# A change to a kernel

A Trainium2 kernel in raw Bass for eight cores. Each change is traced through the code before it is run; then its result is given, and at the end why.

## The inputs

From the reference program:

~~~python
D_MODEL = 1024
BATCH = 4
SEQ = 8192
DEPTH = 1
CHUNK = 64
MIX_WIDTH = D_MODEL
CONV_WIDTH = MIX_WIDTH // 2
CONV_GROUPS = 8
CONV_K = 3
GMLP_WIDTH = MIX_WIDTH - CONV_WIDTH
GMLP_HEADS = 8
GMLP_HEAD_DIM = GMLP_WIDTH // GMLP_HEADS
GMLP_BLOCK = 128
D_FF = 4 * D_MODEL
IN_PROJ = 3 * CONV_WIDTH + 2 * GMLP_WIDTH
EPS = 1e-6
kernel_name = "hybrid_conv_gmlp_parallel_block"
def setup_inputs(seed: int = 0) -> dict:
    key = jax.random.key(seed)
    ks = jax.random.split(key, 16)
    f32 = jnp.float32
    nrm = lambda k, shape, scale: (jax.random.normal(k, shape, f32) * scale)
    return {
        "x": jax.random.normal(ks[0], (BATCH, SEQ, D_MODEL), f32),
        "norm1_g": 1.0 + nrm(ks[1], (DEPTH, D_MODEL), 0.02),
        "w_in": nrm(ks[2], (DEPTH, D_MODEL, IN_PROJ), D_MODEL ** -0.5),
        "conv_w": nrm(ks[3], (DEPTH, CONV_WIDTH, CONV_K), CONV_K ** -0.5),
        "gmlp_ln_g": 1.0 + nrm(ks[4], (DEPTH, GMLP_WIDTH), 0.02),
        "gmlp_ln_b": nrm(ks[5], (DEPTH, GMLP_WIDTH), 0.02),
        "gmlp_ws": nrm(ks[6], (DEPTH, GMLP_HEADS, GMLP_BLOCK, GMLP_BLOCK), GMLP_BLOCK ** -0.5),
        "gmlp_bs": 1.0 + nrm(ks[7], (DEPTH, GMLP_HEADS, GMLP_BLOCK), 0.02),
        "out_norm_conv_g": 1.0 + nrm(ks[8], (DEPTH, CONV_WIDTH), 0.02),
        "out_norm_gmlp_g": 1.0 + nrm(ks[9], (DEPTH, GMLP_WIDTH), 0.02),
        "w_out": nrm(ks[10], (DEPTH, MIX_WIDTH, D_MODEL), MIX_WIDTH ** -0.5),
        "norm2_g": 1.0 + nrm(ks[11], (DEPTH, D_MODEL), 0.02),
        "w_up": nrm(ks[12], (DEPTH, D_MODEL, D_FF), D_MODEL ** -0.5),
        "w_down": nrm(ks[13], (DEPTH, D_FF, D_MODEL), D_FF ** -0.5),
        "final_g": 1.0 + nrm(ks[14], (D_MODEL,), 0.02),
    }
~~~

## The kernel

This version passes the check below. Parts that the changes do not touch are left out, as marked.

~~~python
import contextlib
import random
import numpy as np
import concourse.bass as bass
import concourse.mybir as mybir
from concourse.bass_utils import run_bass_kernel_spmd
F32 = mybir.dt.float32
BF16 = mybir.dt.bfloat16
F16 = mybir.dt.float16
ALU = mybir.AluOpType
AF = mybir.ActivationFunctionType
NCORES = 8
D = 1024
SEQ = 8192
BATCH = 4
TOK = SEQ * BATCH // NCORES
MT = 512
NMT = TOK // MT
NGRP = NMT // 2
EPS = 1e-6
NPRM = 52
HW = 32
KB = 1024
ENGS = ("pe", "act", "dve", "pool", "sp")
DMA_FIRST, DMA_LAT = 2.3, {"sp": 2.0, "act": 2.0, "pool": 3.5}
class Op:
    __slots__ = ("eng", "fn", "dma_key", "deps", "needs_inc", "sem", "semval", "waits", "idx", "occ", "dur",
                 "nbytes", "preds", "succs", "npred", "ready_t", "start", "finish", "key", "banks", "opens", "late",
                 "margin", "packet",
                 "fixed")
class Bank:
    def __init__(self, log):
        self.ops, self.left, self.phys = [], 0, None
        log.append(self)
    def __getitem__(self, ix):
        return Late(self, lambda t: t[ix])
    def keys(self):
        return [("ps", id(self))]
class Late:
    def __init__(self, bank, fn):
        self.bank, self.fn = bank, fn
    def rearrange(self, *a, **k):
        return Late(self.bank, lambda t: self.fn(t).rearrange(*a, **k))
    def ap(self):
        return self.fn(self.bank.phys)
def real(x):
    return x.ap() if isinstance(x, Late) else x
class Queues:
    def __init__(self, rate=310e3):
        self.rate, self.t, self.work = rate, DMA_FIRST, {"sp": [], "pool": [], "act": []}
    def drain(self, work, until):
# ... lines 52 to 65 left out
        return end
    def issue(self, eng, t, nbytes, weight):
        if t > self.t:
            self.drain(self.work, t)
            self.t = t
        self.work[eng].append([float(nbytes), weight])
        return self.drain({q: [list(x) for x in w] for q, w in self.work.items()}, 1e9)[eng] + DMA_LAT[eng]
class Sched:
    def __init__(self):
        self.ops = []
        self.last_w = {}
        self.readers = {}
        self.groups = {}
    def add(self, eng, fn, reads=(), writes=(), occ=0.1, dur=None, dma_key=None, nbytes=0, key=None, banks=(), margin=0.0,
            packet=1.0, group=None):
        op = Op()
        op.margin, op.packet = margin, packet
        op.eng, op.fn, op.dma_key, op.idx, op.nbytes = eng, fn, dma_key, len(self.ops), nbytes
        op.occ = occ
        op.dur = occ + 0.09 if dur is None else dur
        op.key, op.fixed = op.idx if key is None else key, key is not None
        op.banks = banks
        op.opens = None
        for b in banks:
            if not b.ops:
                op.opens = b
            b.ops.append(op)
            b.left += 1
        op.deps, op.needs_inc, op.sem, op.semval, op.waits = [], False, None, None, []
        deps = {}
        for k in reads:
            for w in self.last_w.get(k, ()):
                deps[id(w)] = w
        for k in writes:
            joins = group is not None and self.groups.get(k, (None, None))[0] == group
            for w in self.groups[k][1] if joins else list(self.last_w.get(k, ())) + self.readers.get(k, []):
                deps[id(w)] = w
        for k in reads:
            self.readers.setdefault(k, []).append(op)
        for k in writes:
            if group is not None and self.groups.get(k, (None, None))[0] == group:
                self.last_w[k].append(op)
                continue
            self.groups[k] = (group, list(self.last_w.get(k, ())) + self.readers.get(k, []))
            self.last_w[k] = [op]
            self.readers[k] = []
        deps.pop(id(op), None)
        op.deps = list(deps.values())
        self.ops.append(op)
        return op
# ... lines 116 to 186 left out
        def dur(o):
            return o.dur if o.dma_key is None else o.occ + o.nbytes / dma_rate + DMA_LAT[o.eng] + 2 * o.margin
# ... lines 189 to 212 left out
    def place(self, ops, phys, lat=0.12):
# ... lines 214 to 231 left out
        while True:
            best = None
            for e in ENGS:
# ... lines 235 to 238 left out
                def ready_at(o):
                    if o.opens is None:
                        return o.ready_t
                    if len(free) <= reserve and o.idx > unopened[min(3, len(unopened) - 1)]:
                        return 1e9
                    return max(o.ready_t, soon)
# ... lines 245 to 247 left out
                op = min((o for o in lst if ready_at(o) <= horizon), key=lambda o: (o.key, o.idx))
                if best is None or (horizon, op.idx) < best[0]:
                    best = ((horizon, op.idx), op)
            if best is None:
# ... lines 252 to 260 left out
            op.start = st
            occ = op.occ
            if op.eng == "pe":
                if st - t_free["pe"] > 3.0:
                    cold = 3.4
                if cold > 0:
                    occ *= 2
                    cold -= occ
            t_free[op.eng] = st + occ
            if op.dma_key is not None:
                op.finish = queues.issue(op.eng, st + op.occ, op.nbytes, op.packet) + op.margin
            else:
                op.finish = st + op.dur - op.occ + occ
            order.append(op)
            for b in op.banks:
# ... lines 276 to 285 left out
    def resolve(self):
        keys = []
        for op in self.ops:
            op.waits = [d for d in op.deps if not (d.eng == "pe" and op.eng == "pe")]
            for d in op.waits:
                d.needs_inc = True
# ... lines 292 to 326 left out
    def __init__(self, nc, base):
        self.nc, self.base = nc, base
    def buf(self, name, off, shape, dt):
        esz = 4 if dt == F32 else 2
        n = int(np.prod(shape))
        t = self.nc.alloc_sbuf_tensor_at(name, [128] + list(shape), dt, offset=self.base + off)
        return Buf(t, off, n * esz // shape[0])
class Buf:
    def __init__(self, t, off, stride):
        self.t, self.off, self.stride = t, off, stride
    def __getitem__(self, ix):
        return self.t[ix]
    def keys(self, i=0, n=1):
        a = self.off + i * self.stride
        b = self.off + (i + n) * self.stride
        return [("sb", p) for p in range(a // KB, (b + KB - 1) // KB)]
def build_program():
    nc = bass.Bass("TRN2", target_bir_lowering=False)
    S = Sched()
    def din(name, shape):
        return nc.dram_tensor(name, shape, F32, kind="ExternalInput").ap()
# ... lines 348 to 357 left out
    wo_d = din("wo", [2, 128, 4 * 1024])
    wup_d = din("wup", [16, 128, 2048])
    wdn_d = din("wdn", [2, 4, 128, 4096])
    oN = nc.dram_tensor("oN", [NMT, 4, 128, 1024], F32, kind="ExternalOutput").ap()
    x1_d = nc.dram_tensor("x1_s", [NMT, 4, 128, 1024], F32, kind="Internal").ap()
    h2_d = nc.dram_tensor("h2_s", [NMT, MT, 1024], F16, kind="Internal").ap()
    wsu_d = nc.dram_tensor("wsu_s", [16, 128, 3584], F16, kind="Internal").ap()
    wsd_d = nc.dram_tensor("wsd_s", [2, 4, 128, 8, 512], F16, kind="Internal").ap()
    es = contextlib.ExitStack()
    with es:
        base = (nc.sbuf_base + 1023) // 1024 * 1024
        ar = Arena(nc, base)
        PS = [es.enter_context(nc.psum_tensor(f"PS{i}", [128, MT], F32)) for i in range(8)]
        PRM = ar.buf("PRM", 0, [NPRM], F32)
        ONESD = ar.buf("ONESD", 256, [128], BF16)
        ONESE = ar.buf("ONESE", 512, [128], BF16)
        ONE1 = ar.buf("ONE1", 768, [64], F16)
        SMALL = ar.buf("SMALL", 1 * KB, [64], F32)
        BIAS = ar.buf("BIAS", 2 * KB, [4, 128], F32)
        WST = ar.buf("WST", 4 * KB, [8, 128], F16)
        EPST = SMALL[:, 0:1]
        LNS, LNR, WMEAN = SMALL[:, 4:8], SMALL[:, 8:12], SMALL[:, 16:24]
        SSX, SS1, SSF = SMALL[:, 36:40], SMALL[:, 40:44], SMALL[:, 48:56]
        o = 6
        WV = ar.buf("WV", o * KB, [8, 512], F16)
        WCXB = [ar.buf(f"WCXB{c}", (o + 8 + 6 * c) * KB, [8, 3, 128], F16) for c in range(4)]
        WU = ar.buf("WU", (o + 32) * KB, [8, 512], F16)
        DUMP = [ar.buf(f"DUMP{i}", (o + 40 + i) * KB, [MT], BF16) for i in range(2)]
        DUMPW = ar.buf("DUMPW", (o + 40) * KB, [2, MT], BF16)
        Z = ar.buf("Z", (o + 42) * KB, [4, 640], F32)
        YA = ar.buf("YA", (o + 52) * KB, [4, MT], F32)
        YB = ar.buf("YB", (o + 60) * KB, [4, MT], F32)
        SQ = [ar.buf(f"SQ{i}", (o + a) * KB, [4, MT], BF16) for i, a in enumerate((78, 68))]
        YN = ar.buf("YN", (o + 68) * KB, [7, 4, MT // 2], F16)
        HT = [ar.buf("HT0", (o + 126) * KB, [8, MT], F16), ar.buf("HT1", (o + 82) * KB, [8, MT], F16)]
        XQ = [ar.buf(f"XQ{i}", (o + a) * KB, [8, MT], BF16) for i, a in enumerate((126, 90))]
        PREP = [ar.buf(f"PREP{i}", (o + a) * KB, [7, 4, 128], F16) for i, a in enumerate((90, 97))]
        RS1 = [ar.buf(f"RS1{i}", (o + a) * KB, [MT], F32) for i, a in enumerate((78, 68))]
        HTK = [ar.buf(f"HTK{i}", (o + a) * KB, [2, MT], F16) for i, a in enumerate((104, 106, 108, 198))]
        RSX = ar.buf("RSX", (o + 104) * KB, [MT], F32)
        X = [ar.buf(f"X{i}", (o + a) * KB, [8, MT], F32) for i, a in enumerate((134, 110, 150))]
        STG = [ar.buf(f"STG{i}", (o + a) * KB, [4, MT], F32) for i, a in enumerate((134, 142, 182, 166, 174))]
        STC = [ar.buf(f"STC{i}", (o + a) * KB, [4, 3, 128], F32) for i, a in enumerate((134, 142, 182, 166, 174))]
        WO = ar.buf("WO", (o + 166) * KB, [7, 4, MT], F16)
        VH = ar.buf("VH", (o + 194) * KB, [4, MT], F16)
        RU = [ar.buf(f"RU{i}", (o + 8 * i) * KB, [7, 4, 128], F16) for i in range(6)]
        RD = [ar.buf(f"RD{i}", (o + 8 * i) * KB, [8, 512], F16) for i in range(6)]
        A2 = ar.buf("A2", (o + 48) * KB, [8, 7, MT], BF16)
        SN = [ar.buf(f"SN{i}", (o + a) * KB, [3, MT], F32) for i, a in enumerate((104, 142, 182))]
        SN4 = ar.buf("SN4", (o + 110) * KB, [MT], F32)
        DUMPF = ar.buf("DUMPF", (o + 112) * KB, [2, MT], BF16)
        H2 = ar.buf("H2", (o + 114) * KB, [7, 4, MT], F16)
        R = [ar.buf("RA", (o + 150) * KB, [8, MT], F32), ar.buf("RB", (o + 166) * KB, [8, MT], F32)]
        GFR = ar.buf("GFR", (o + 188) * KB, [2, MT], F32)
        assert base + (o + 200) * KB <= nc.sbuf_top
        XH = YB[:, 0, 0:8 * HW].rearrange("p (k j) -> p k j", k=8)
        RSH = YB[:, 1, 0:HW]
        CH = YB[:, 2, 0:4 * HW].rearrange("p (c j) -> p c j", c=4)
        ZH = YB[:, 3, 0:4 * HW].rearrange("p (c j) -> p c j", c=4)
        HQ = [ar.buf("HQ0", (o + 68) * KB, [8, HW], BF16), ar.buf("HQ1", (o + 69) * KB, [8, HW], F16)]
        SQH, HH = HQ[0][:, :, :], HQ[1][:, :, :]
        WSB = [ar.buf(f"WSB{i}", (o + 150 + 2 * i) * KB, [MT], F32) for i in range(3)]
        BSF = WSB[2][:, :].rearrange("p (c i) -> p c i", c=4)
        WSF = [WSB[i][:, :].rearrange("p (h i) -> p h i", h=4) for i in range(2)]
        G1, G2, GF, GCONV, GGM, GLN, BLN, CW = 0, 8, 16, 24, 28, 32, 36, 40
        CONST, ONES = [("const",)], [("const0",)]
        def pcol(b, k):
            return PRM[:, b + k:b + k + 1]
        rot = {}
        def nxt(name, n):
            v = rot.get(name, 0)
            rot[name] = (v + 1) % n
            return v
        banks = []
        def bank8():
            return Bank(banks)
        def pe(bank, mms, reads):
            def fn(e):
                ins = None
                for (o_, l, r, st, sp) in mms:
                    ins = e.matmul(real(o_), lhsT=l, rhs=r, start=st, stop=sp, skip_group_check=True)
                return ins
            occ = sum(max(r.shape[-1], 64) for (_o, _l, r, _s, _p) in mms) / 2370.0
            S.add("pe", fn, reads=reads, writes=bank.keys(), occ=occ, dur=occ + 0.2, banks=[bank])
        def act(out, in_, func, reads, writes, n=MT, **kw):
            aps = sum(1 for v in kw.values() if not isinstance(v, (int, float)))
            S.add("act", lambda e: e.activation(out=out, in_=real(in_), func=func, **kw), reads=reads, writes=writes,
                  occ=(n / 1.2 + 100 + 70 * aps) / 1000, dur=(n / 1.2 + 290 + 70 * aps) / 1000,
                  banks=[in_.bank] if isinstance(in_, Late) else [])
        def dve(fn, reads, writes, n=MT, rate=1, src=None):
            S.add("dve", fn, reads=reads, writes=writes, occ=(n / rate + 90) / 960,
                  dur=(n / rate + 237) / 960, banks=[src.bank] if isinstance(src, Late) else [])
        def tt(out, in0, in1, op, reads, writes, n=MT, rate=1):
            dve(lambda e: e.tensor_tensor(out=out, in0=real(in0), in1=in1, op=op), reads, writes, n, rate, in0)
        def stt(out, in0, scalar, in1, op0, op1, reads, writes, n=MT):
            dve(lambda e: e.scalar_tensor_tensor(out=out, in0=real(in0), scalar=scalar, in1=in1, op0=op0, op1=op1),
                reads, writes, n + 53, 1, in0)
        def scale(ap, col, keys, n):
            dve(lambda e: e.tensor_scalar(out=ap, in0=ap, scalar1=col, scalar2=None, op0=ALU.mult), keys + CONST,
                keys, n, 4)
        def dma(eng, out, in_, reads, writes, dkey, nbytes, key=None, margin=0.5, packet=1.0):
            S.add(eng, lambda e: e.dma_start(out=out, in_=in_), reads=reads, writes=writes, dma_key=dkey,
                  nbytes=nbytes, occ={"sp": 0.6, "act": 0.5, "pool": 1.0}[eng], key=key, margin=margin, packet=packet)
        def rstd(out_ap, bank, n, writes, in_ap=None, reads=None):
            act(out_ap, bank[:, 0:n] if in_ap is None else in_ap, AF.Ln,
                (bank.keys() if reads is None else reads) + ONES, writes, n=n, bias=EPST, scale=1.0)
            act(out_ap, out_ap, AF.Exp, writes, writes, n=n, scale=-0.5)
        def halve(q, n):
            h = n // 2
            tt(q[:, 0:h, :], q[:, 0:h, :], q[:, h:n, :], ALU.add, q.keys(0, n), q.keys(0, h), n=h * MT, rate=2)
        def warm(reads, n):
            bank = bank8()
            pe(bank, [(bank[:, 0:128], ONESD[:, :], ONESD[:, :], True, True)] * n, ONES + reads)
        def stats(src, q, n, ones, rows=2, first=False):
            bank = bank8()
            for j in range(0, n, 2):
                act(q[:, j:j + 2, :], src[:, j:j + 2, :], AF.Square, src.keys(j, 2), q.keys(j, 2), n=2 * MT)
            while n > rows:
                halve(q, n)
                n //= 2
            for i in range(0, n, 2):
                pe(bank, [(bank[:, :], ones[:, :], q[:, j, :], j == 0, j == n - 1) for j in (i, i + 1)],
                   q.keys(i, 2) + ONES)
                if first:
                    warm(q.keys(i, 2), 8 if i + 2 < n else 52)
            return bank
        def first(n=[-1000]):
            n[0] += 1
            return n[0]
        def load_x(m, chain=None):
            b = X[(m + 1) % 3]
            for j in range(4):
                after = [] if chain is None else chain[-3]
                landed = [("landed", "x", m, j)]
                dma("sp" if m < 3 else "pool", rows(b, j), xN[m, j], after, b.keys(2 * j, 2) + landed,
                    ("xl", m < 3, (m + 1) % 3, j),
                    4 * 128 * 2 * MT, key=first() if m < 3 else None, margin=0.5 if m < 2 else 4.0)
                if chain is not None:
                    chain.append(landed)
        def load_first(js):
            for j in js:
                src = xT[0, :, 2 * MT * j:2 * MT * (j + 1)].rearrange("p (k t) -> p k t", k=2)
                dma("sp", X[1][:, 2 * j:2 * j + 2, :], src, [], X[1].keys(2 * j, 2), ("xf", j), 4 * 128 * 2 * MT,
                    key=first())
        def rows(b, s):
            return b[:, 2 * s:2 * s + 2, :].rearrange("p a n -> p (a n)")
        def turn(out, in_, reads, writes, dkey, nbytes, group=None, margin=1.0):
            S.add("sp", lambda e: e.dma_start_transpose(out=out, in_=in_), reads=reads, writes=writes, dma_key=dkey,
                  nbytes=2.6 * nbytes, occ=0.6, margin=margin, packet=0.7, group=group)
        def squares(b, s, dump, acc, key):
            act(dump[:, :, :], b[:, 2 * s:2 * s + 2, :], AF.Square, b.keys(2 * s, 2), dump.keys(0, 2) + [key],
                n=2 * MT + 170, accum_out=acc)
        def rstd_rows(ap, n, reads, writes):
            act(ap, ap, AF.Ln, reads + ONES, writes, n=n, bias=EPST, scale=1.0 / D)
            act(ap, ap, AF.Exp, writes, writes, n=n, scale=-0.5)
        def normed_rows(b, s, col, reads, x=False):
            i = nxt("htx", 2) if x else 2 + nxt("hth", 2)
            if x:
                dve(lambda e: e.tensor_scalar(out=HTK[i][:, :, :], in0=b[:, 2 * s:2 * s + 2, :], scalar1=col,
                                              scalar2=None, op0=ALU.mult),
                    b.keys(2 * s, 2) + reads, HTK[i].keys(0, 2), n=2 * MT, rate=2)
            else:
                act(HTK[i][:, :, :], b[:, 2 * s:2 * s + 2, :], AF.Identity, b.keys(2 * s, 2) + reads,
                    HTK[i].keys(0, 2), n=2 * MT, scale=col)
            return i, HTK[i][:, :, :].rearrange("p a n -> p (a n)"), HTK[i].keys(0, 2)
        def x_stats(m):
            b = X[(m + 1) % 3]
            for s in range(4):
                squares(b, s, DUMPW, SSX[:, s:s + 1], ("ssx", s))
            keys = [("ssx", s) for s in range(4)]
            rstd_rows(SSX, 4, keys, keys)
        def load_h(m, chain):
            h = HT[m % 2]
            for k in range(0, 8, 4):
                landed = [("landed", "h", m, k)]
                dma("pool", h[:, k:k + 4, :], xT[m, :, MT * k:MT * (k + 4)].rearrange("p (k t) -> p k t", k=4),
                    chain[-3], h.keys(k, 4) + landed, ("hl", m % 2, k), 4 * 128 * 4 * MT,
                    key=first(), margin=1.0, packet=1.7)
                chain.append(landed)
        def x_norm(m):
            b, h = X[(m + 1) % 3], HT[m % 2]
            for s in range(4):
                i, ap, keys = normed_rows(b, s, SSX[:, s:s + 1], [("ssx", s)], True)
                turn(h[:, :, 128 * s:128 * s + 128], ap, keys, h.keys(0, 8), ("xt", i), 2 * 128 * 1024, group=("ht", m), margin=3.0)
        def normalize(out, src, rs, k0, n):
            tt(out[:, k0:k0 + n, :], src[:, k0:k0 + n, :],
               rs[:, :].unsqueeze(1).broadcast_to([128, n, MT]), ALU.mult, src.keys(k0, n) + rs.keys(),
               out.keys(k0, n), n=n * MT)
        def first_norm(m, bank):
            rs, src = (RS1[0], X[1]) if m == 0 else (RSX, HT[m % 2])
            rstd(rs[:, :], bank, MT, rs.keys())
            for k in range(0, 8, 2):
                normalize(HT[m % 2], src, rs, k, 2)
        def halo():
            act(SQH, XH, AF.Square, YB.keys(0), HQ[0].keys(), n=256)
            bank = bank8()
            pe(bank, [(bank[:, 0:HW], ONESD[:, :], SQH[:, k, :], k == 0, k == 7) for k in range(8)],
               HQ[0].keys() + ONES)
            rstd(RSH, bank, HW, YB.keys(1))
            tt(HH, XH, RSH.unsqueeze(1).broadcast_to([128, 8, HW]), ALU.mult, YB.keys(0, 2), HQ[1].keys(), n=8 * HW)
        def halo_c(c):
            w, bank = WCXB[c], bank8()
            pe(bank, [(bank[:, HW * j:HW * (j + 1)], w[:, k, j, :], HH[:, k, :], k == 0, k == 7)
                      for j in range(2) for k in range(8)], HQ[1].keys() + w.keys(0, 8))
            act(CH[:, c, :], bank[:, 0:HW], AF.Identity, bank.keys(), YB.keys(2), n=HW)
            tt(ZH[:, c, :], bank[:, HW:2 * HW], CH[:, c, :], ALU.mult, bank.keys() + YB.keys(2), YB.keys(3), n=HW)
            dve(lambda e: e.tensor_copy(out=Z[:, c, 126:128], in_=ZH[:, c, HW - 2:HW]), YB.keys(3), Z.keys(c), n=2)
        def stage_v(m):
            h = HT[m % 2]
# ... lines 567 to 581 left out
        def stage_conv(m, c):
            h, w = HT[m % 2], WCXB[c]
            bC, bX, bB = bank8(), bank8(), bank8()
            nk = 2 if m < 1 else 4
            for k0 in range(0, 8, nk):
                for j, bank in enumerate((bC, bX, bB)):
                    pe(bank, [(bank[:, :], w[:, k, j, :], h[:, k, :], k == 0, k == 7)
                              for k in range(k0, k0 + nk)], h.keys(k0, nk) + w.keys(k0, nk))
            act(Z[:, c, 128:640], bC[:, :], AF.Identity, bC.keys(), Z.keys(c))
            tt(Z[:, c, 128:640], bX[:, :], Z[:, c, 128:640], ALU.mult, bX.keys() + Z.keys(c), Z.keys(c))
            act(YA[:, c, :], Z[:, c, 128:640], AF.Identity, Z.keys(c) + CONST, YA.keys(c), scale=pcol(CW, 3 * c + 2))
            for i in (1, 0):
                stt(YA[:, c, :], Z[:, c, 126 + i:638 + i], pcol(CW, 3 * c + i), YA[:, c, :], ALU.mult, ALU.add,
                    Z.keys(c) + YA.keys(c) + CONST, YA.keys(c))
            tt(YA[:, c, :], bB[:, :], YA[:, c, :], ALU.mult, bB.keys() + YA.keys(c), YA.keys(c))
            act(Z[:, c, 126:128], Z[:, c, 638:640], AF.Identity, Z.keys(c), Z.keys(c), n=2)
        def stage_su(m, c):
            h = HT[m % 2]
            bS, bU = bank8(), bank8()
            pe(bS, [(bS[64 * hh:64 * hh + 64, t * 128:(t + 1) * 128],
                     VH[:, t, (2 * c + hh) * 64:(2 * c + hh + 1) * 64], WST[:, 2 * c + hh, :], True, True)
                    for t in range(4) for hh in range(2)], VH.keys(0, 4) + WST.keys(0, 8))
            pe(bU, [(bU[:, :], WU[:, k, c * 128:(c + 1) * 128], h[:, k, :], k == 0, k == 7) for k in range(8)],
               h.keys(0, 8) + WU.keys(0, 8))
            bias_b = BIAS[:, c, :].unsqueeze(1).broadcast_to([128, 4, 128])
            stt(YB[:, c, :].rearrange("p (t i) -> p t i", t=4), bS[:, :].rearrange("p (t i) -> p t i", t=4),
                pcol(GLN, c), bias_b, ALU.mult, ALU.add, bS.keys() + [("BIAS",)] + CONST, YB.keys(c))
            tt(YB[:, c, :], bU[:, :], YB[:, c, :], ALU.mult, bU.keys() + YB.keys(c), YB.keys(c))
        def y_norm(src, q, quads, rows):
            rs = RS1[SQ.index(q)]
            rstd(rs[:, :], stats(src, q, 4, ONESE, rows), MT, rs.keys())
            for i, quad in enumerate(quads):
                ts = slice(i * MT // 2, (i + 1) * MT // 2)
                tt(YN[:, quad, :, :], src[:, :, ts], rs[:, ts].unsqueeze(1).broadcast_to([128, 4, MT // 2]), ALU.mult,
                   src.keys(0, 4) + rs.keys(), YN.keys(quad), n=2 * MT)
        def out_proj(m):
            x = X[(m + 1) % 3]
            for u in range(2):
                def prod(bank, p, first, last):
                    a, b = p
                    pe(bank, [(bank[:, :], YN[:, b, k, 128 * u:128 * u + 128], WO[:, a, k, :], first and k == 0,
                               last and k == 3) for k in range(4)],
                       YN.keys(b) + WO.keys(a))
                def add(h, d_, bank):
                    j = 2 * (2 * h + u) + d_
                    tt(x[:, j, :], bank[:, :], x[:, j, :], ALU.add, bank.keys() + x.keys(j), x.keys(j))
                winograd(prod, add, 0, 1)
                for h in range(2):
                    s = 2 * h + u
                    squares(x, s, DUMPW if m + 1 < NMT else DUMPF, SS1[:, 2 * u + h:2 * u + h + 1], ("ss1", u, h))
                    dma("sp", x1_d[m, s], rows(x, s), x.keys(2 * s, 2), [("x1", m, s)], ("xs", (m + 1) % 3, s),
                        4 * 128 * 2 * MT, margin=3.0)
                keys = [("ss1", u, h) for h in range(2)]
                rstd_rows(SS1[:, 2 * u:2 * u + 2], 2, keys, keys)
                for h in range(2):
                    s = 2 * h + u
                    i, ap, hk = normed_rows(x, s, SS1[:, 2 * u + h:2 * u + h + 1], [("ss1", u, h)])
                    dma("act", h2_d[m, 128 * s:128 * s + 128, :], ap, hk, [("h2d", m, s)], ("hs", i), 2 * 128 * 1024)
        def wsum(p, n):
            tt(p[:, 4, :, :], p[:, 3, :, :], p[:, 2, :, :], ALU.add, p.keys(2, 2), p.keys(4), n=4 * n, rate=2)
            tt(p[:, 3:6:2, :, :], p[:, 0:1, :, :].broadcast_to([128, 2, 4, n]), p[:, 3:5, :, :], ALU.subtract,
               p.keys(0) + p.keys(3, 2), p.keys(3) + p.keys(5), n=8 * n, rate=2)
            tt(p[:, 6, :, :], p[:, 1, :, :], p[:, 5, :, :], ALU.add, p.keys(1) + p.keys(5), p.keys(6), n=4 * n, rate=2)
        def combine(p, dst, src, dkeys, reads, margin):
            i, lkey, skey = dkeys
            dma("pool", p[:, 0:4, :, :], src, reads,
                p.keys(0, 4), lkey, 4 * 128 * 2048, margin=margin, packet=1.7)
            wsum(p, 128)
            dma("sp", dst, p[:, :, :, :], p.keys(0, 7), [("ws", i)], skey, 2 * 128 * 3584, margin=5.0, packet=1.4)
        def prep(i, n):
            combine(PREP[n], wsu_d[i].rearrange("p (a k n) -> p a k n", a=7, k=4),
                    wup_d[i].rearrange("p (a k n) -> p a k n", a=4, k=4), (i, ("pl", n), ("ps", n)),
                    WO.keys(3) if i < 2 else [], 5.0)
        def half(i, pace):
            p, a, h = i // 8, (0, 1, 3, 2)[i // 2 % 4], i % 2
            dma("pool", wsd_d[p, a, 64 * h:64 * h + 64].rearrange("p q n -> p (q n)"), wdn_d[p, a, 64 * h:64 * h + 64],
                pace, [("wd", p, a, h)], ("wh", i % 4), 4 * 64 * 4096, margin=5.0, packet=1.7)
        P1, P2, P3, P4, P5, P6, P7 = (0, 3), (1, 4), (6, 1), (2, 6), (4, 2), (5, 5), (3, 0)
        RG = len(RU)
        LAST = (P1, P2, P5, P6, P3, P7, P4)
        ORDER = (P1, P2, P6, P7, P4, P5, P3)
        free = list(range(RG))
        cur = {}
        def load_w(n):
            s, kind = free.pop(0), plan[n]
            if kind[0] == "c":
                b, i = RU[s], kind[1]
                dma("pool", b[:, 0:4, :, :], wup_d[i].rearrange("p (a k n) -> p a k n", a=4, k=4), [], b.keys(0, 4),
                    ("wc", s), 4 * 128 * 2048, margin=4.0, packet=1.7)
                wsum(b, 128)
                dma("sp", wsu_d[i].rearrange("p (a k n) -> p a k n", a=7, k=4), b[:, :, :, :], b.keys(0, 7),
                    [("ws", i)], ("wt", s), 2 * 128 * 3584, margin=3.0, packet=1.4)
                return s
            if kind[0] == "u":
                b = RU[s]
                dma("sp", b[:, :, :, :], wsu_d[kind[1]].rearrange("p (a k n) -> p a k n", a=7, k=4), [("ws", kind[1])],
                    b.keys(0, 7), ("wl", s), 2 * 128 * 3584, margin=3.0, packet=1.4)
                return s
            b, (_, p, a) = RD[s], kind
            cur[a] = s
            def form(i, x, y, op):
                d, x, y = RD[cur[i]], RD[cur[x]], RD[cur[y]]
                for q in (0, 4):
                    tt(d[:, q:q + 4, :], x[:, q:q + 4, :], y[:, q:q + 4, :], op, x.keys(q, 4) + y.keys(q, 4),
                       d.keys(q, 4), n=4 * MT, rate=2)
            if kind[0] == "d":
                dma("sp", b[:, :, :], wsd_d[p, a], [("wd", p, a, h) for h in range(2)], b.keys(0, 8), ("wl", s),
                    2 * 128 * 4096, margin=3.0, packet=1.4)
            elif a == 4:
                form(4, 3, 2, ALU.add)
# ... lines 692 to 697 left out
        def tsum(v, kf, n, done=[]):
            tt(v(0, 3, 2), v(1, 3, 1), v(2, 4, 1), ALU.subtract, kf(1) + kf(2) + kf(3), kf(0) + kf(2), n=2 * n, rate=2)
            tt(v(5, 6, 1), v(2, 3, 1), v(1, 2, 1), ALU.subtract, kf(1) + kf(2), kf(5), n=n, rate=2)
            tt(v(6, 7, 1), v(4, 5, 1), v(5, 6, 1), ALU.add, kf(4) + kf(5), kf(6) + done, n=n, rate=2)
        def h2_part(g, h):
            m = 2 * g + h
            for kk in range(2):
                q = ((3, 2), (4, 1))[kk][h]
                turn(H2[:, q, :, :], h2_d[m, :, 512 * kk:512 * kk + 512], [("h2d", m, s) for s in range(4)], h2k(q),
                     ("h2t", q), 2 * 512 * 512, margin=4.0)
                for k in range(4):
                    scale(H2[:, q, k, :], pcol(G2, 4 * kk + k), h2k(q, k), MT)
        def h2_stage(g):
            h2_part(g, 0)
            h2_part(g, 1)
            h2_sums()
        def h2_sums():
            tsum(lambda i, j, d: H2[:, i:j:d, :, :], h2k, 4 * MT)
        def h2k(q, k=None):
            a = H2.off + q * 4 * KB
            return [("sb", p) for p in (range(a // KB, a // KB + 4) if k is None else [a // KB + k])]
        def a2k(q, j):
            return [("sb", (A2.off + (q * 7 + j) * KB) // KB)]
        def add_x1(g, h, s, pace):
            m, k = 2 * g + h, R[h].keys(2 * s, 2)
            S.add("pool", lambda e: e.dma_start(out=rows(R[h], s), in_=x1_d[m, s], accum_op=ALU.add),
                  reads=[("x1", m, s)] + pace + k, writes=k, dma_key=("rl", h, s), nbytes=6 * 128 * 2 * MT, occ=1.0,
                  margin=4.0)
        def banks_acd():
            return bank8(), bank8(), bank8()
        def up_unit(q, s):
            bA, bC, bD = banks_acd()
            w = RU[s]
            def prod(bank, p, first, last):
                a, b = p
                pe(bank, [(bank[:, :], w[:, a, k, :], H2[:, b, k, :], first and k == 0, last and k == 3)
                          for k in range(4)], h2k(b) + w.keys(a))
            A, C, Dk = bA.keys(), bC.keys(), bD.keys()
            sn = SN[nxt("sn", 3)]
            def add(i, bank):
                tt(sn[:, i, :], bank[:, :], sn[:, i, :], ALU.add, bank.keys() + sn.keys(i), sn.keys(i))
            def snap(i, bank):
                act(sn[:, i, :], bank[:, :], AF.Identity, bank.keys(), sn.keys(i))
            prod(bA, P1, True, False)
            snap(2, bA)
            prod(bD, P2, True, True)
            add(2, bD)
            prod(bC, P5, True, False)
            snap(0, bC)
            act(sn[:, 2, :], sn[:, 2, :], AF.Relu, sn.keys(2), sn.keys(2))
            prod(bA, P6, False, False)
            snap(1, bA)
            prod(bC, P3, False, True)
            add(1, bC)
            act(A2[:, q, 3, :], sn[:, 2, :], AF.Square, sn.keys(2), a2k(q, 3))
            prod(bA, P7, False, False)
            add(0, bA)
            prod(bA, P4, False, True)
            act(SN4[:, :], bA[:, :], AF.Relu, A, SN4.keys())
            act(A2[:, q, 4, :], SN4[:, :], AF.Square, SN4.keys(), a2k(q, 4))
            stt(A2[:, q, 1:3, :], sn[:, 0:2, :], 0.0, sn[:, 0:2, :], ALU.max, ALU.mult, sn.keys(0, 2),
                a2k(q, 1) + a2k(q, 2), n=2 * MT)
            tsum(lambda i, j, d: A2[:, q, i:j:d, :], lambda j: a2k(q, j), MT, [("up", q)])
        def winograd(prod, add, d1, d2):
            bA, bC, bD = banks_acd()
# ... lines 763 to 765 left out
            add(0, d1, bD)
            prod(bC, P5, True, False)
            add(1, d2, bC)
            prod(bA, P6, False, False)
            add(1, d1, bA)
            prod(bC, P3, False, True)
            add(1, d1, bC)
            prod(bA, P7, False, False)
            add(1, d2, bA)
            prod(bA, P4, False, True)
            add(0, d2, bA)
        def down(finish, turn_over, between, opens):
            chains = [{P1: bA, P6: bA, P7: bA, P4: bA, P2: bD, P5: bC, P3: bC}
                      for bA, bC, bD in (banks_acd() for _ in range(4))]
            adds = {P1: (0, 0), P2: (0, 0), P5: (1, 1), P6: (1, 0), P3: (1, 0), P7: (1, 1), P4: (0, 1)}
            def step(p, w, s, done=[]):
                a, b = p
                bank = chains[s][p]
                pe(bank, [(bank[:, :], A2[:, q, b, 128 * s:128 * s + 128], w[:, q, :], p in (P1, P2, P5) and q == 0,
                           p in (P2, P3, P4) and q == 7) for q in range(8)],
                   [x for q in range(8) for x in a2k(q, b)] + w.keys(0, 8))
                h, d_ = adds[p]
                b, j = R[h], 2 * s + d_
                if opens and p in (P1, P6, P7, P4):
                    act(b[:, j, :], bank[:, :], AF.Identity, bank.keys(), b.keys(j) + done)
                else:
                    tt(b[:, j, :], bank[:, :], b[:, j, :], ALU.add, bank.keys() + b.keys(j), b.keys(j) + done)
            if turn_over is not None:
                for p in ORDER[:5]:
                    n = cur[p[0]]
                    for s in range(4):
                        step(p, RD[n], s)
                        if p is P4:
                            gains(turn_over, 0, s)
                    free.append(n)
                    refill(1)
                ns = [cur[p[0]] for p in ORDER[5:]]
                for s in range(4):
                    for p, n in zip(ORDER[5:], ns):
                        step(p, RD[n], s, [("dn", s)])
                    piece(turn_over, 0, s, [("dn", s - 1)] if s else [])
                    gains(turn_over, 1, s)
                free.extend(ns)
                refill(2)
                return
            together = 7 if finish is None else 3
            for p in (ORDER if finish is None else LAST)[:together]:
                n = cur[p[0]]
                for s in range(4):
                    step(p, RD[n], s, [("pd", p)])
                free.append(n)
                refill(1)
                between(p)
            if finish is not None:
                ws = [RD[cur[p[0]]] for p in LAST[3:]]
                for s in range(4):
                    for p, w in zip(LAST[3:], ws):
                        step(p, w, s)
                    finish(s)
        def gains(g, h, s):
            squares(R[h], s, DUMPF, SSF[:, 2 * s + h:2 * s + h + 1], ("ssf", s, h))
            rstd_rows(SSF[:, 2 * s + h:2 * s + h + 1], 1, [("ssf", s, h)], [("ssf", s, h)])
        def piece(g, h, s, after):
            b = R[h]
            for d_ in range(2):
                j = 2 * s + d_
                stt(b[:, j, :], b[:, j, :], SSF[:, 2 * s + h:2 * s + h + 1], GFR[:, d_, :], ALU.mult, ALU.mult,
                    b.keys(j) + GFR.keys(d_) + [("ssf", s, h)] + after, b.keys(j))
            dma("sp", oN[2 * g + h, s], rows(b, s), b.keys(2 * s, 2), [("out", 2 * g + h, s)], ("os", h, s),
                4 * 128 * 2 * MT, margin=2.0)
        load_first(range(2))
        dma("sp", XH, xh, [], YB.keys(0), ("misc", 4), 128 * KB, key=first())
        dma("sp", PRM[:, :], prm_d, [], [("prm",)], ("misc", 0), 4 * 128 * NPRM, key=first())
        load_first(range(2, 4))
        x0 = X[1]
        gate = [x0.keys(2), x0.keys(4), x0.keys(6)]
        stage = [3, 4, 2, 0, 1]
        def wload(dst, src, name, nbytes):
            landed = [("landed",) + name]
            i = stage.pop(0)
            stage.append(i)
            dma("sp", dst[i], src, gate[-3], STG[i].keys(0, 4) + landed, ("w", i), nbytes, key=first())
            gate.append(landed)
            return i
        def consts(e):
            e.memset(ONESD[:, :], 1.0 / D)
            e.memset(ONESE[:, :], 1.0 / 512.0)
            e.memset(ONE1[:, :], 1.0)
            return e.memset(EPST, EPS)
        S.add("dve", consts, writes=[("const0",)], occ=0.6)
        dve(lambda e: e.tensor_copy(out=SMALL[:, 32:33], in_=EPST), [("const0",), ("prm",)], CONST, n=1)
        act(SMALL[:, 33:34], EPST, AF.Square, [("const0",)], [("table",)], n=1)
        halo()
        first_norm(0, stats(X[1], XQ[0], 8, ONESD, 8, True))
        def gain(out, in_, col, reads, writes, n):
            dve(lambda e: e.tensor_scalar(out=out, in0=in_, scalar1=col, scalar2=None, op0=ALU.mult),
                reads + CONST, writes, n, 2)
        wcxb = [wcxb_d[c].rearrange("p (k j n) -> p k j n", k=8, j=3) for c in range(4)]
        def load_c(c):
            for k in (0, 4):
                i = wload([b[:, :, :, :] for b in STC], wcxb[c][:, k:k + 4, :, :], ("c", c, k), 768 * KB)
                for k_ in range(4):
                    gain(WCXB[c][:, k + k_, :, :], STC[i][:, k_, :, :], pcol(G1, k + k_), STC[i].keys(k_),
                         WCXB[c].keys(k + k_), 384)
# ... lines 870 to 889 left out
        after = gate[-3]
        for i, (dst, src) in enumerate(((WSF[0], wst_d[:, 0:4, :]), (WSF[1], wst_d[:, 4:8, :]), (BSF, bsf_d))):
            dma("sp", dst, src, after, WSB[i].keys(), ("misc", i + 1), 256 * KB, key=first())
        for k in (0, 4):
            i = wload([b[:, :, :] for b in STG], wu_d[:, k:k + 4, :], ("u", k), 1024 * KB)
# ... lines 895 to 903 left out
        def bias():
            for h in range(2):
                dve(lambda e, h=h: e.tensor_copy(out=WST[:, 4 * h:4 * h + 4, :], in_=WSF[h]), WSB[h].keys(),
                    WST.keys(4 * h, 4))
            dve(lambda e: e.memset(WST[64:128, :, 0:64], 0.0), WST.keys(0, 8), WST.keys(0, 8))
            bank = bank8()
            pe(bank, [(bank[64 * hh:64 * hh + 64, c * 128:(c + 1) * 128], ONE1[:, :], WST[:, 2 * c + hh, :], True, True)
                      for c in range(4) for hh in range(2)], WST.keys(0, 8) + CONST)
            tt(BIAS[:, :, :], bank[:, :].rearrange("p (c i) -> p c i", c=4),
               PRM[:, BLN:BLN + 4].unsqueeze(2).broadcast_to([128, 4, 128]), ALU.mult, bank.keys() + CONST, [("BIAS",)])
            tt(BIAS[:, :, :], BIAS[:, :, :], BSF, ALU.add, [("BIAS",)] + WSB[2].keys(), [("BIAS",)])
        def late_loads():
            stage[:] = [0, 1, 2]
            for i, kk, mm in ((0, 0, 0), (1, 1, 0), (2, 1, 1), (3, 0, 1)):
                n = wload([b[:, :, :] for b in STG],
                          wo_d[kk].rearrange("p (k n) -> p k n", k=4)[:, :, MT * mm:MT * (mm + 1)], ("o", i), 1024 * KB)
                for k in range(4):
                    if i < 2:
                        gain(WO[:, i, k, :], STG[n][:, k, :], pcol(GCONV, 4 * kk + k), STG[n].keys(k), [WO.keys(i)[k]], MT)
                    else:
                        act(WO[:, i, k, :], STG[n][:, k, :], AF.Identity, STG[n].keys(k) + CONST, [WO.keys(i)[k]],
                            scale=pcol(GCONV, 4 * kk + k))
            wsum(WO, MT)
            load_x(0, gate)
            load_h(2, gate)
            load_x(1, gate)
            load_x(2, gate)
        slots = []
        plan = [i for g in range(NGRP) for p in range(2) for i in
                [("c" if g == 0 and p == 1 else "u", 8 * p + q) for q in range(8)] + [("d", p, a) for a in (0, 1, 3, 2)] +
                [("s", p, a) for a in (4, 5, 6)]]
        pos = {"n": 0}
        def use(n):
            return [slots.pop(0) for _ in range(n)]
        def refill(n):
            for _ in range(n):
                if pos["n"] < len(plan):
                    s = load_w(pos["n"])
                    if s is not None:
                        slots.append(s)
                    pos["n"] += 1
        def up(q):
            (s,) = use(1)
            up_unit(q, s)
            free.append(s)
            refill(1)
        def half_some(m, pace):
            if m >= 1 and pos["half"] < 10:
                half(pos["half"], pace)
                pos["half"] += 1
        def prep_some(m):
            if m >= 1 and pos["prep"] < 8:
                n = pos["prep"]
                prep(n, n % 2)
                pos["prep"] += 1
        pos["prep"] = pos["half"] = 0
        for m in range(NMT):
            last = m + 1 == NMT
            for c in range(1, 4):
                if m == 0:
                    if c == 1:
                        continue
                    halo_c(c)
                    if c == 2:
                        bias()
                if m != 1 or c >= 2:
                    stage_conv(m, c)
                if c == 2:
                    half_some(m, YA.keys(c))
            if m == 1:
                first_norm(2, stats(HT[0], XQ[1], 8, ONESD, 8))
            y_norm(YA, SQ[0], (3, 2), 2 if m else 4)
            if last:
                refill(4)
            for c in range(4):
                stage_su(m, c)
                if c == 2 or c == 0 and m == 2:
                    prep_some(m)
                if c == 3 and m in (4, 5, 6):
                    half_some(m, YB.keys(c))
            if last:
                h2_part(0, 1)
                h2_sums()
            if m == 0:
                late_loads()
            if 0 < m < NMT - 2:
                x_stats(m + 2)
            y_norm(YB, SQ[1], (4, 1), 2 if m else 4)
            tsum(lambda i, j, d: YN[:, i:j:d, :, :], lambda j: YN.keys(j), 2 * MT)
            if last:
                refill(2)
                up(0)
                up(1)
            else:
                stage_v(m + 1)
            if m == NMT - 2:
                h2_part(0, 0)
            if 0 < m < NMT - 2:
                x_norm(m + 2)
            for c in range(2 if m == 0 else 0):
                stage_conv(m + 1, c)
            out_proj(m)
            if not last and m > 0:
                stage_conv(m + 1, 0)
            if m + 3 < NMT:
                load_x(m + 3)
        dma("pool", GFR[:, :, :].rearrange("p a n -> p (a n)"), gfr_d, [], GFR.keys(0, 2), ("gf",), 4 * 128 * 1024)
        for g in range(NGRP):
            for p in range(2):
                for q in range(2 if g == 0 and p == 0 else 0, 8):
                    up(q)
                    if g == 0 and p == 0 and 2 <= q < 6:
                        half(8 + q, [("up", q)])
                    if p == 0 and g > 0 and q % 2 == 0:
                        piece(g - 1, 1, q // 2, [("up", q - 1)] if q else [])
                    if p == 1 and q % 2 == 0:
                        add_x1(g, 1, q // 2, [("up", q)])
                if p == 1 and g + 1 < NGRP:
                    h2_stage(g + 1)
                def finish(s):
                    for h in (1, 0):
                        gains(NGRP - 1, h, s)
                        piece(NGRP - 1, h, s, [])
                ends = g == NGRP - 1 and p == 1
                def between(p_):
                    if g == 0 and p == 0 and p_ in (P2, P6):
                        half({P2: 14, P6: 15}[p_], [("pd", p_)])
                    if p == 0 and p_ in (P4, P5, P3):
                        for s in {P4: (0,), P5: (1, 2), P3: (3,)}[p_]:
                            add_x1(g, 0, s, [("pd", p_)])
                down(finish if ends else None, g if p == 1 and not ends else None, between, p == 0)
        S.schedule(PS)
        dma_keys = S.resolve()
        eng_sems = {e_: es.enter_context(nc.semaphore(f"sem_{e_}")) for e_ in ENGS}
        dma_sems = {k: es.enter_context(nc.semaphore("dma_" + "_".join(str(x) for x in k))) for k in dma_keys}
        S.assign(eng_sems, dma_sems)
        block = es.enter_context(nc.Block())
        @block.tensor
        def _(e):
            S.emit("pe", e)
        @block.scalar
        def _(e):
            S.emit("act", e)
        @block.vector
        def _(e):
            S.emit("dve", e)
        @block.gpsimd
        def _(e):
            S.emit("pool", e)
        @block.sync
        def _(e):
            S.emit("sp", e)
            for k in dma_sems:
                if k[0] == "os":
                    e.wait_ge(dma_sems[k], S.final_dma[k])
    return nc
_CACHE = {}
def _host_inputs(inp):
# ... lines 1062 to 1064 left out
    def cols(v, n):
        return f(v).reshape(n, 128).T
# ... lines 1067 to 1100 left out
    for c in range(NCORES):
        b, half = c // 2, c % 2
        t0 = half * TOK
        xc = x[b, t0:t0 + TOK, :]
        xh = np.zeros((HW, D), np.float32)
        if half == 1:
            xh[HW - 2:HW] = x[b, t0 - 2:t0, :]
        m = dict(shared)
# ... lines 1109 to 1113 left out
def kernel(**inputs):
    if "nc" not in _CACHE:
        _CACHE["nc"] = build_program()
    nc = _CACHE["nc"]
    maps = _host_inputs(inputs)
    res = run_bass_kernel_spmd(nc, maps, core_ids=list(range(NCORES)))
    out = np.empty((BATCH, SEQ, D), np.float32)
    for c in range(NCORES):
        b, half = c // 2, c % 2
        out[b, half * TOK:(half + 1) * TOK, :] = np.asarray(res.results[c]["oN"]).reshape(TOK, D)
    return out
~~~

## The check

Each version is built for the chip and then run in the instruction-level simulator with its race detector on. The run must end, and the outputs must be finite and agree with the reference within bounds. A version can fail by a data race, a semaphore race, a deadlock, NaN or inf, wrong values, a read of memory that it has not written, or a refusal by the build. The simulator fills memory that was never written with NaN and refuses most reads of bytes that still belong to an earlier tile. The race detector takes semaphore waits and drains, with what follows from them, as order. Queue order serves between TensorE's matmuls and transposes, except in the row-tile case below; on another engine it does not order a compute instruction's write after an earlier compute instruction's read, whatever the distance. It also counts as data races, when nothing orders them, two engines on one PSUM bank and 32-partition quadrant, reads included; two matmuls from different row tiles of one tiling mode into one bank and quadrant; and two Pool instructions in which different Q7 cores both read or both write the same 16 partitions, the cores being counted from each operand's start partition. A wait on an engine's compute instruction covers its earlier compute instructions. Most reads of SBUF or PSUM bytes last written under another tensor's name are refused, padding included.

## Change 1, to the kernel above

~~~diff
--- before.py
+++ after.py
@@ -391,9 +391,9 @@
         YN = ar.buf("YN", (o + 68) * KB, [7, 4, MT // 2], F16)
         HT = [ar.buf("HT0", (o + 126) * KB, [8, MT], F16), ar.buf("HT1", (o + 82) * KB, [8, MT], F16)]
         XQ = [ar.buf(f"XQ{i}", (o + a) * KB, [8, MT], BF16) for i, a in enumerate((126, 90))]
-        PREP = [ar.buf(f"PREP{i}", (o + a) * KB, [7, 4, 128], F16) for i, a in enumerate((90, 97))]
+        PREP = [ar.buf(f"PREP{i}", (o + a) * KB, [7, 4, 128], F16) for i, a in enumerate((90,))]
         RS1 = [ar.buf(f"RS1{i}", (o + a) * KB, [MT], F32) for i, a in enumerate((78, 68))]
-        HTK = [ar.buf(f"HTK{i}", (o + a) * KB, [2, MT], F16) for i, a in enumerate((104, 106, 108, 198))]
+        HTK = [ar.buf(f"HTK{i}", (o + a) * KB, [2, MT], F16) for i, a in enumerate((104, 106, 98, 108, 198, 100, 102))]
         RSX = ar.buf("RSX", (o + 104) * KB, [MT], F32)
         X = [ar.buf(f"X{i}", (o + a) * KB, [8, MT], F32) for i, a in enumerate((134, 110, 150))]
         STG = [ar.buf(f"STG{i}", (o + a) * KB, [4, MT], F32) for i, a in enumerate((134, 142, 182, 166, 174))]
@@ -503,7 +503,7 @@
             return b[:, 2 * s:2 * s + 2, :].rearrange("p a n -> p (a n)")
         def turn(out, in_, reads, writes, dkey, nbytes, group=None, margin=1.0):
             S.add("sp", lambda e: e.dma_start_transpose(out=out, in_=in_), reads=reads, writes=writes, dma_key=dkey,
-                  nbytes=2.6 * nbytes, occ=0.6, margin=margin, packet=0.7, group=group)
+                  nbytes=2.6 * nbytes, occ=0.6, margin=margin, packet=0.2, group=group)
         def squares(b, s, dump, acc, key):
             act(dump[:, :, :], b[:, 2 * s:2 * s + 2, :], AF.Square, b.keys(2 * s, 2), dump.keys(0, 2) + [key],
                 n=2 * MT + 170, accum_out=acc)
@@ -511,7 +511,7 @@
             act(ap, ap, AF.Ln, reads + ONES, writes, n=n, bias=EPST, scale=1.0 / D)
             act(ap, ap, AF.Exp, writes, writes, n=n, scale=-0.5)
         def normed_rows(b, s, col, reads, x=False):
-            i = nxt("htx", 2) if x else 2 + nxt("hth", 2)
+            i = nxt("htx", 3) if x else 3 + nxt("hth", 4)
             if x:
                 dve(lambda e: e.tensor_scalar(out=HTK[i][:, :, :], in0=b[:, 2 * s:2 * s + 2, :], scalar1=col,
                                               scalar2=None, op0=ALU.mult),
@@ -648,14 +648,14 @@
                 p.keys(0, 4), lkey, 4 * 128 * 2048, margin=margin, packet=1.7)
             wsum(p, 128)
             dma("sp", dst, p[:, :, :, :], p.keys(0, 7), [("ws", i)], skey, 2 * 128 * 3584, margin=5.0, packet=1.4)
-        def prep(i, n):
-            combine(PREP[n], wsu_d[i].rearrange("p (a k n) -> p a k n", a=7, k=4),
-                    wup_d[i].rearrange("p (a k n) -> p a k n", a=4, k=4), (i, ("pl", n), ("ps", n)),
-                    WO.keys(3) if i < 2 else [], 5.0)
+        def prep(i, pace):
+            combine(PREP[0], wsu_d[i].rearrange("p (a k n) -> p a k n", a=7, k=4),
+                    wup_d[i].rearrange("p (a k n) -> p a k n", a=4, k=4), (i, ("pl",), ("ps",)), pace, 5.0)
         def half(i, pace):
             p, a, h = i // 8, (0, 1, 3, 2)[i // 2 % 4], i % 2
-            dma("pool", wsd_d[p, a, 64 * h:64 * h + 64].rearrange("p q n -> p (q n)"), wdn_d[p, a, 64 * h:64 * h + 64],
-                pace, [("wd", p, a, h)], ("wh", i % 4), 4 * 64 * 4096, margin=5.0, packet=1.7)
+            dst = wsd_d[p, a, 64 * h:64 * h + 64].rearrange("p (u q) n -> u p (q n)", u=2)
+            dma("pool", dst, wdn_d[p, a, 64 * h:64 * h + 64].rearrange("p (u n) -> u p n", u=2),
+                pace, [("wd", p, a, h)], ("wh", i), 4 * 64 * 4096, margin=5.0, packet=2.0)
         P1, P2, P3, P4, P5, P6, P7 = (0, 3), (1, 4), (6, 1), (2, 6), (4, 2), (5, 5), (3, 0)
         RG = len(RU)
         LAST = (P1, P2, P5, P6, P3, P7, P4)
@@ -947,16 +947,13 @@
             up_unit(q, s)
             free.append(s)
             refill(1)
-        def half_some(m, pace):
-            if m >= 1 and pos["half"] < 10:
-                half(pos["half"], pace)
-                pos["half"] += 1
-        def prep_some(m):
-            if m >= 1 and pos["prep"] < 8:
-                n = pos["prep"]
-                prep(n, n % 2)
-                pos["prep"] += 1
-        pos["prep"] = pos["half"] = 0
+        def early(m):
+            pace = [("x1", m, 1)]
+            for kind in EARLY[m]:
+                pos[kind] += 1
+                (prep if kind == "p" else half)(pos[kind] - 1, pace)
+        EARLY = ["", "ph", "php", "ph", "php", "phhh", "phhh", ""]
+        pos["p"] = pos["h"] = 0
         for m in range(NMT):
             last = m + 1 == NMT
             for c in range(1, 4):
@@ -968,8 +965,6 @@
                         bias()
                 if m != 1 or c >= 2:
                     stage_conv(m, c)
-                if c == 2:
-                    half_some(m, YA.keys(c))
             if m == 1:
                 first_norm(2, stats(HT[0], XQ[1], 8, ONESD, 8))
             y_norm(YA, SQ[0], (3, 2), 2 if m else 4)
@@ -977,10 +972,6 @@
                 refill(4)
             for c in range(4):
                 stage_su(m, c)
-                if c == 2 or c == 0 and m == 2:
-                    prep_some(m)
-                if c == 3 and m in (4, 5, 6):
-                    half_some(m, YB.keys(c))
             if last:
                 h2_part(0, 1)
                 h2_sums()
@@ -1007,6 +998,7 @@
                 stage_conv(m + 1, 0)
             if m + 3 < NMT:
                 load_x(m + 3)
+            early(m)
         dma("pool", GFR[:, :, :].rearrange("p a n -> p (a n)"), gfr_d, [], GFR.keys(0, 2), ("gf",), 4 * 128 * 1024)
         for g in range(NGRP):
             for p in range(2):
@@ -1016,8 +1008,11 @@
                         half(8 + q, [("up", q)])
                     if p == 0 and g > 0 and q % 2 == 0:
                         piece(g - 1, 1, q // 2, [("up", q - 1)] if q else [])
-                    if p == 1 and q % 2 == 0:
+                    if p == 1 and g > 0 and q % 2 == 0:
                         add_x1(g, 1, q // 2, [("up", q)])
+                    if p == 1 and g == 0 and q >= 2:
+                        for h, s in (((0, 0), (0, 1)), ((0, 2), (0, 3)), ((1, 0),), ((1, 1),), ((1, 2),), ((1, 3),))[q - 2]:
+                            add_x1(0, h, s, [("up", q)])
                 if p == 1 and g + 1 < NGRP:
                     h2_stage(g + 1)
                 def finish(s):
@@ -1028,7 +1023,7 @@
                 def between(p_):
                     if g == 0 and p == 0 and p_ in (P2, P6):
                         half({P2: 14, P6: 15}[p_], [("pd", p_)])
-                    if p == 0 and p_ in (P4, P5, P3):
+                    if p == 0 and g > 0 and p_ in (P4, P5, P3):
                         for s in {P4: (0,), P5: (1, 2), P3: (3,)}[p_]:
                             add_x1(g, 0, s, [("pd", p_)])
                 down(finish if ends else None, g if p == 1 and not ends else None, between, p == 0)
~~~

### Trace

1. Hunks in order.
- PREP shrinks to one buffer at offset 90. Offsets are in KB after `o`.
- HTK grows to seven 2 KB buffers at 104, 106, 98, 108, 198, 100, 102.
- `turn`: `packet` 0.7 to 0.2, cost model only.
- `normed_rows`: x path rotates slots 0..2, h path slots 3..6; DMA keys ("xt",0..2), ("hs",3..6).
- `prep` always uses PREP[0], keys ("pl",), ("ps",), and reads `pace` instead of `WO.keys(3)`.
- `half`: both access patterns become `u p ...` with u=2; key ("wh", i) instead of ("wh", i % 4).
- `early(m)` with table EARLY replaces `half_some` and `prep_some`, paced on ("x1", m, 1).
- The old call sites go; `early(m)` runs at the end of each m.
- `add_x1` for g=0, both h, is now in the p=1 up loop at q=2..7 (h=1 was already in that loop); `between` does it only for g>0.

2. SBUF layout. Does a new HTK slot collide? PREP0 is 7·4·128·2 = 7168 B, 90..97. HTK2 is 98..100, HTK5 100..102, HTK6 102..104, HTK0 104..106, HTK1 106..108, HTK3 108..110, HTK4 198..200. All are disjoint, KB aligned and under 200, so the assert is unchanged. XQ1 covers 90..98, overlapping of these PREP0 only. A2 is 8·7·512·2 = 57344 B, 48..104, so it overlays HTK2, 5 and 6. `Buf.keys` and `a2k` both give ("sb", KB index), so A2 writes depend on earlier HTK readers.

3. Does A2 overwrite a live HTK at m=7? `up(0)` and `up(1)` precede `out_proj(7)` and write A2 q=0,1: 48..62. HTK5 and HTK6 lie in q=7 (97..104), written by `up(7)` after `out_proj(7)` in program order, with WAR deps through the keys on the ("hs", i) DMA readers. Each HTK slot is fully written in `normed_rows` before `turn` or the store reads it. A2 slices are all written by `up_unit` and `tsum` before `down`. No stale-name read arises.

4. Rotation. `x_norm` runs for m=1..5, four calls each: slots 0,1,2,0 | 1,2,0,1 | and so on. Reuse writes HTK[i] after the earlier `turn` via the readers list. The next DMA on ("xt", i) depends on that write, so one DMA per semaphore is in flight. The h path gives 3,4,5,6 per `out_proj`, with the same chain on ("hs", i). All transposes stay on "sp", a single stream.

5. `early` counts. "p": 1+2+1+2+1+1 = 8, wsu 0..7. "h": 1+1+1+1+3+3 = 10, halves 0..9. Later `half(8 + q)` for q=2..5 gives 10..13, and `between` gives 14, 15, so all 16 are covered once. The plan for g=0, p=0 loads "u" 0..7. The first `refill(4)` is at m=7, after prep 7 was added at m=6, so `last_w[("ws", i)]` exists. Halves 0..7 (p=0) are added before "d" loads of p=0. The p=1 "d" loads are plan entries 23..26, reached in the p=1 up loop, after halves 14 and 15.

6. PREP0 reuse. The `combine` load writes `p.keys(0, 4)`: bytes 90..94, stride 1 KB. It depends on the previous store, which reads `p.keys(0, 7)`. `wsum` writes slots 3..6 after the load. Hence ("pl",) and ("ps",) each have one DMA in flight. The first prep (end of m=1) follows `stats(HT[0], XQ[1], ...)` in program order, and the keys order it after the XQ1 readers. The removed `WO.keys(3)` read was pacing; `prep` does not touch WO. The `pace` key ("x1", m, 1) is written by `out_proj(m)` at u=1, h=0, before `early(m)`.

7. `half` shape. `wsd_d[p, a, 64 rows]` is [64, 8, 512]; the view is [2, 64, 2048] with `(q n)` contiguous (q=4). The source [64, 4096] becomes [2, 64, 2048]. Element (u, p, j) maps to flat column 2048u + j on both sides, so the data is the same. Both sides are DRAM, so the partition rule for SBUF patterns does not apply. The cast from fp32 to fp16 stays on the pool queue, as required. The leading dim 2 lowers the engine count. The Trainium skill's "DMA: Bandwidth & Descriptors" says that on SWDGE all 16 engines post their increment whatever the shape, so the count remains 16. Rows are 2048-element runs, 128 in all, so descriptors are few.

8. Semaphore count. Old ("wh", i % 4) shared four semaphores; each half now has its own, which removes sharing. DMA keys from printed lines: xl 12+12, xf 4, misc 5, w 5, hl about 4, xt 3, xs 12, hs 4, pl/ps 2, wh 16, wc/wt/wl up to 18, h2t 4, rl 8, os 8, gf 1. That is about 118, plus 5 engine semaphores. The net growth is +12+1+2−2 = 13, against 256 per core. How many the builder reserves, the Trainium skill does not say here; `resolve` and `assign` are left out. A single-element key ("pl",) names "dma_pl", like the existing ("gf",).

9. Moved `add_x1(0, h, s)`. It accumulates x1 into `R[h]` rows s, so R must already be opened. `down` for p=0 has `opens` true, in ORDER P1, P2, P6, P7, P4, P5, P3. P1 opens (h0,d0), P6 (h1,d0), P7 (h1,d1), P4 (h0,d1), for all four s. So all of R[0] and R[1] is written before the p=1 up loop. The new calls are q=2: (0,0),(0,1); q=3: (0,2),(0,3); q=4..7: (1,0)..(1,3). That is eight calls, each (h, s) once. The old g=0 sites are both disabled by `g > 0`, so nothing is added twice. For g≥1 the old sites still fire.

10. Order around the accumulate. `reads=... + k, writes=k` with `k = R[h].keys(2 * s, 2)` puts it after the last p=0 add and before the p=1 `tt` adds and `gains`. Those steps are added later, in `down` for p=1 with `opens` false. ("x1", m, s) was written in `out_proj`. The pace ("up", q) is written by `tsum` in the `up(q)` just before, and as a reader the DMA only delays the next `up(q)` writer in g=1. Key ("rl", h, s) is reused at g=1 only after `piece` and the new opening write of the same keys. Addition order changes only the fp32 rounding.

11. Deadlock. All dependencies built in `add` point to earlier ops in program order. `place` orders the queues and allots banks and is partly left out. The new ops hold no bank, and the bank-opening ops are unchanged in sequence. The `packet` values alter estimated finish times and through them the queue order and bank allotment of `place`, while waits come from `op.deps`.

12. Weighing. No printed line shows a fault. The riskiest new access is the moved accumulating DMA into R for g=0, closed by `reads=... + k, writes=k` in `add_x1` together with the opening writes of step 9. Next is the A2 overlay on HTK2/5/6, closed by shared ("sb", KB) keys. Residual risks are the semaphore supply, the builder's handling of the 3-D cast DMA, and a reshuffled schedule in unseen code. The forecast is a pass.

Verdict before the run: it passes the check (chance of passing: 80 in 100).

### Result

The version passed the check. It also gave the right result on a Trainium2 chip.

## Why change 1 passed

A near version failed with a semaphore race:

~~~text
SemaphoreRace: Pool (I-12127) increments semaphore 171:dma_wh_3 from 32 to 48 and is not ordered after SP (I-12521)'s wait for it >= 32, which can be met by Pool (I-12119) (incremented it to 32) and also by this update: on hardware the wait may pass after either.
~~~

From that version to this one:

~~~diff
--- before.py
+++ after.py
@@ -656,5 +656,5 @@
             dst = wsd_d[p, a, 64 * h:64 * h + 64].rearrange("p (u q) n -> u p (q n)", u=2)
             dma("pool", dst, wdn_d[p, a, 64 * h:64 * h + 64].rearrange("p (u n) -> u p n", u=2),
-                pace, [("wd", p, a, h)], ("wh", i % 4), 4 * 64 * 4096, margin=5.0, packet=2.0)
+                pace, [("wd", p, a, h)], ("wh", i), 4 * 64 * 4096, margin=5.0, packet=2.0)
         P1, P2, P3, P4, P5, P6, P7 = (0, 3), (1, 4), (6, 1), (2, 6), (4, 2), (5, 5), (3, 0)
         RG = len(RU)
@@ -1009,6 +1009,9 @@
                     if p == 0 and g > 0 and q % 2 == 0:
                         piece(g - 1, 1, q // 2, [("up", q - 1)] if q else [])
-                    if p == 1 and q % 2 == 0:
+                    if p == 1 and g > 0 and q % 2 == 0:
                         add_x1(g, 1, q // 2, [("up", q)])
+                    if p == 1 and g == 0 and q >= 2:
+                        for h, s in (((0, 0), (0, 1)), ((0, 2), (0, 3)), ((1, 0),), ((1, 1),), ((1, 2),), ((1, 3),))[q - 2]:
+                            add_x1(0, h, s, [("up", q)])
                 if p == 1 and g + 1 < NGRP:
                     h2_stage(g + 1)
@@ -1021,5 +1024,5 @@
                     if g == 0 and p == 0 and p_ in (P2, P6):
                         half({P2: 14, P6: 15}[p_], [("pd", p_)])
-                    if p == 0 and p_ in (P4, P5, P3):
+                    if p == 0 and g > 0 and p_ in (P4, P5, P3):
                         for s in {P4: (0,), P5: (1, 2), P3: (3,)}[p_]:
                             add_x1(g, 0, s, [("pd", p_)])
~~~

The weak point is `half`, a Pool DMA into `wsd_d` that touches no SBUF key. With `("wh", i % 4)`, `dma_wh_3` serves halves 3, 7, 11 and 15. At 16 each, 32 is likely half 7 (p=0, a=2, h=1) and 48 half 11. SP's wait is likely the "d" load reading `("wd", p, a, h)`.

The passing kernel has the same key. There half 7 read `YA.keys(c)` at m=6, c=2. The m=7 write of `YA[:, c, :]` waited for it, so half 11, paced on `("up", q)` at q=3, came after its completion. The new `pace = [("x1", m, 1)]` is written once, so no later write waits on the half. No printed line then keeps halves 7 and 11 from being in flight together.

The message reflects the rule: a wait that either increment can meet is a race when the later increment is ordered neither after the wait nor after the increments that the wait counted. The Trainium skill's "DMA: Bandwidth & Descriptors" agrees: with two DMAs in flight on one semaphore, the later one's early engine completions can fill the count before the earlier data has landed.

`("wh", i)` gives each of the 16 halves its own semaphore, incremented once, so only its own landing meets the wait. That this line alone cures the near version is not run.

The trace in hindsight. Step 8 held the deciding line, "each half now has its own, which removes sharing", but treated it as a matter of semaphore supply (118 keys and growth of 13 both recount). The trace never noted that dropping the `YA`/`YB` pacing removed the wait that had put half 11 after half 7's completion under `i % 4`. Step 12 therefore ranked the moved `add_x1` as riskiest and named `half` only through its 3-D cast DMA, not through its semaphore. Steps 5, 8 and 11 rested partly on left-out `load_w`, `resolve`, `assign` and `place`. The passing build and the chip run settle the three residual doubts: semaphore supply, the 3-D cast DMA and the reshuffled schedule.

To carry over. When a DMA's pacing read is moved to a key that nothing rewrites, list the DMAs sharing its semaphore and check what still orders the next one after this one's completion. If nothing does, look for a separate semaphore per DMA.
